# A change to a kernel

A Trainium2 kernel in Tile. Each change is traced through the code before it is run; then its result is given, and at the end why.

## The inputs

From the reference program:

~~~python
D_MODEL = 1024
BATCH = 1
SEQ = 1024
DEPTH = 1
DEC_BATCH = 8
DEC_SEQ = 1
PAST_LEN = 2048
PAGE_SIZE = 128
HEAD_DIM = 64
ATTN_PATTERNS = ((128, 1), (512, 4), (2048, 16))
N_PATTERNS = len(ATTN_PATTERNS)
ATTN_HG = 8
WIN_KEYS = 128
ATTN_QKV = N_PATTERNS * 3 * ATTN_HG * HEAD_DIM
ATTN_OUT = ATTN_HG * HEAD_DIM
ROPE_THETA = 10000.0
ATTN_SCALE = HEAD_DIM ** -0.5
NEG_INF = -1e30
SSD_INNER = D_MODEL
SSD_HEADDIM = 64
SSD_HEADS = SSD_INNER // SSD_HEADDIM
SSD_GROUPS = 2
SSD_HPG = SSD_HEADS // SSD_GROUPS
SSD_STATE = 128
SSD_CONV = 4
SSD_CONV_DIM = SSD_INNER + 2 * SSD_GROUPS * SSD_STATE
SSD_CHUNK = 128
MIX_IN = ATTN_QKV + SSD_INNER + SSD_CONV_DIM + SSD_HEADS
MIX_OUT = ATTN_OUT + SSD_INNER
FFN_HIDDEN = -(-8 * D_MODEL // (3 * 256)) * 256
NORM_EPS = 1e-6
kernel_name = 'hymba_ssd_dilated_swa_decoder_step'
_first_inputs = setup_inputs
_narrow_inputs = setup_inputs
~~~

The reference program's inputs, by name, type and shape:

~~~text
x_prompt: float32 [1, 1024, 1024]
x_sample: float32 [8, 1, 1024]
cache_kv_w128: float32 [1, 8, 128, 2, 8, 64]
cache_kv_w512: float32 [1, 8, 512, 2, 8, 64]
cache_kv_w2048: float32 [1, 8, 2048, 2, 8, 64]
state_conv: float32 [1, 8, 3, 1536]
state_ssm: float32 [1, 8, 16, 64, 128]
norm_mix_pre: float32 [1, 1024]
norm_mix_post: float32 [1, 1024]
norm_ffn_pre: float32 [1, 1024]
norm_ffn_post: float32 [1, 1024]
w_in: float32 [1, 1024, 7184]
w_out: float32 [1, 1536, 1024]
conv_w: float32 [1, 4, 1536]
conv_b: float32 [1, 1536]
dt_bias: float32 [1, 16]
a_log: float32 [1, 16]
d_skip: float32 [1, 16]
ssd_norm_w: float32 [1, 1024]
w_ffn_in: float32 [1, 1024, 5632]
w_ffn_out: float32 [1, 2816, 1024]
~~~

## The kernel

This version passes the check below. Parts that the changes do not touch are left out, as marked.

~~~python
from contextlib import ExitStack, contextmanager
import numpy as np
import concourse.bass as bass
import concourse.tile as tile
from concourse import mybir
F32 = mybir.dt.float32
F32R = mybir.dt.float32r
AF = mybir.ActivationFunctionType
ALU = mybir.AluOpType
AX = mybir.AxisListType
PSUM = bass.MemoryType.PSUM
DRAM = bass.MemoryType.DRAM
P = 128
D = 1024
S = 1024
NB = 8
T = S + NB
KT = D // P
CW = T // 3
CH = [(i * CW, (i + 1) * CW) for i in range(3)]
CL = [(0, 388), (388, 776), (776, T)]
LW = 388
GAP = ((1, 1, 3), (1, 1, 4), (2, 4, 8))
HID = 2816
HT = HID // P
NG = 3
WIN = (128, 512, 2048)
DIL = (1, 4, 16)
PKW = tuple(min(w, S) for w in WIN)
HP = 4
PAST = 2048
EPS = 1e-6
HB = T // 4
CACHE = ((4, 0), (4, 1), (4, 2), (5, 0), (5, 2), (6, 1), (7, 0), (7, 2))
RATE = (0.35, 0.43)
NEG = -1e30
SCALE = 0.125
PC_NORM = 0
PC_CW = PC_NORM + 5 * 8
PC_CB = PC_CW + 48
PC_DS = PC_CB + 12
PC_N = PC_DS + 8
MIX_PRE, MIX_POST, FFN_PRE, FFN_POST, SSD_NORM = range(5)
def trunk(tc, a, o):
# ... lines 45 to 47 left out
    def prio(kind):
        old, tc.cur_priority = tc.cur_priority, ctr[kind]
        yield
        ctr[kind], tc.cur_priority = tc.cur_priority, old
    es = ExitStack()
    def pool(stack, name, bufs=1, space=None, side=None):
        kw = {}
        if space is not None:
            kw["space"] = space
        if side is not None:
            kw["side"] = side
        return stack.enter_context(tc.tile_pool(name=name, bufs=bufs, **kw))
    const = pool(es, "const", side="left")
    rowp = pool(es, "row", 2, side="left")
    actp = pool(es, "act", 16, side="left")
# ... lines 63 to 68 left out
    pst = pool(es, "pst", 1, PSUM)
    psn = pool(es, "psn", 1, PSUM)
    dram = pool(es, "dram", 1, DRAM)
    def dtile(name, shape):
        return dram.tile(shape, F32, name=name)
    def side_ps(name="sp"):
        return pss.tile([P, 512], F32, tag="sp", name=name)
    def att_ps(name="ap"):
        p = {"sps": psa, "nps": psn}.get(name, pst)
        return p.tile([P, 512], F32, tag="ap", name=name)
# ... lines 79 to 96 left out
    def after(ins, first):
        tc.add_manual_dep(ins.ins, first.ins.name,
                          mybir.DependencyInfo(mybir.DependencyClass.Sync, mybir.DependencyReason.DATA),
                          reason="order")
    def behind(ins, prev):
        tc.add_manual_dep(ins.ins, prev.ins.name,
                          mybir.DependencyInfo(mybir.DependencyClass.NoSync, mybir.DependencyReason.DATA),
                          reason="order")
    def next_copy(ins):
        pace[1] += pace[0]
        if copies and pace[1] >= 1:
            pace[1] -= 1
            d, s = copies.pop()
            after(nc.sync.dma_start(out=d, in_=s), ins)
    ident = const.tile([P, P], F32, name="ident")
    ones = const.tile([P, P], F32, name="ones")
    par = const.tile([P, PC_N], F32, name="par")
    dat = const.tile([P, HP * NB], F32, name="dat")
    epst = const.tile([P, 1], F32, name="epst")
    def nw(which, k):
        c = PC_NORM + which * 8 + k
        return par[:, c:c + 1]
    nload = [0]
    def load_w(src, cols, share=False, kind="w"):
        with prio(kind):
            wr = wrp.tile([P, 1024], F32, tag="wr", name="wr")
            wh = whp.tile([P, 1024], F32R, tag="wh", name="wh")
            wl = wlp.tile([P, 1024], F32R, tag="wl", name="wl")
            nc.sync.dma_start(out=wr[:, :cols], in_=src)
            nload[0] += 1
            if nload[0] == 1:
                for q in range(4):
                    qs = slice(q * 256, (q + 1) * 256)
                    nc.gpsimd.tensor_scalar(out=wh[:, qs], in0=wr[:, qs], scalar1=1.0, scalar2=0.0, op0=ALU.mult,
                                            op1=ALU.add)
                    nc.gpsimd.tensor_tensor(out=wl[:, qs], in0=wr[:, qs], in1=wh[:, qs], op=ALU.subtract)
            elif share == 2:
                nc.scalar.copy(wh[:, :cols], wr[:, :cols])
                nc.gpsimd.tensor_tensor(out=wl[:, :cols], in0=wr[:, :cols], in1=wh[:, :cols], op=ALU.subtract)
            elif share and nload[0] % 2:
                nc.scalar.copy(wh[:, :cols], wr[:, :cols])
                nc.vector.tensor_tensor(out=wl[:, :cols], in0=wr[:, :cols], in1=wh[:, :cols], op=ALU.subtract)
            else:
                nc.scalar.copy(wh[:, :cols], wr[:, :cols])
                nc.vector.tensor_tensor(out=wl[:, :cols], in0=wr[:, :cols], in1=wh[:, :cols], op=ALU.subtract)
        return wh, wl
    def unit(ps, w, hs, ls, c, ch=CH):
        wh, wl = w
        c0, c1 = ch[c]
        n = len(hs)
        with prio("main"):
            for k in range(n):
                ws = slice(k * P, (k + 1) * P)
                for j, (x, y) in enumerate(((wh, hs[k]), (wl, hs[k]), (wh, ls[k]))):
                    last = nc.tensor.matmul(ps, x[:, ws], y[:, c0:c1], start=(k == 0 and j == 0),
                                            stop=(k == n - 1 and j == 2))
        return last
    gpools = [psg]
    ngp = [0]
    def gps(name="g", cw=CW):
        q = gpools[ngp[0] % len(gpools)]
        ngp[0] += 1
        if q is psg:
            return q.tile([P, 512], F32, tag="g", name=name)[:, :cw]
        return q.tile([P, 512], F32, tag="sp" if q is pss else "ap", name=name)[:, :cw]
    def gemm(src, cols, hs, ls, evac, cc=(0, 1, 2), share=False, ends=None):
        w = load_w(src, cols, share)
        for c in cc:
            ps = gps()
            last = unit(ps, w, hs, ls, c)
            if ends:
                ends[0][ends[1], c] = last
            with prio("evac"):
                next_copy(evac(c, ps))
        return last
    def rms(src_ps, dst):
        nc.scalar.activation(out=dst, in_=src_ps, func=AF.Sqrt, bias=epst, scale=1.0 / D)
        nc.vector.reciprocal(dst, dst)
# ... lines 175 to 181 left out
    xh = [actp.tile([P, T], F32R, tag="act", name=f"xh{k}") for k in range(KT)]
    xl = [actp.tile([P, T], F32R, tag="act", name=f"xl{k}") for k in range(KT)]
    with ExitStack() as ps0:
        xp = pool(ps0, "xp", 3, side="left")
        sp = pool(ps0, "sqp", 3, side="left")
        for c, (c0, c1) in enumerate(CH):
            xc = xp.tile([P, KT, CW], F32, tag="xc", name="xc")
            with prio("evac"):
                ssq = side_ps("ssq")
                for k in range(KT):
                    nc.sync.dma_start(out=xc[:, k], in_=a["xT"][k, :, c0:c1])
                    sq = sp.tile([P, CW], F32, tag="sq", name="sq")
                    nc.scalar.activation(out=sq, in_=xc[:, k], func=AF.Square)
                    nc.tensor.matmul(ssq[:, :CW], ones, sq, start=(k == 0), stop=(k == KT - 1))
                r = sp.tile([P, CW], F32, tag="r", name="r")
# ... lines 197 to 206 left out
    def scaled(dst, ps, c, r):
        c0, c1 = CH[c]
        return nc.vector.tensor_tensor(out=dst, in0=ps, in1=r[:dst.shape[0], c0:c1], op=ALU.mult)
# ... lines 210 to 233 left out
    cos = rc.tile([P, T], F32, name="cos")
    sin = rc.tile([P, T], F32, name="sin")
    mask = ac.tile([P, 2 * P], F32, name="mask")
    mask2 = ac.tile([P, P], F32, name="mask2")
    dec = [const.tile([P, NG, HP, NB], F32, name=f"dec{i}") for i in range(3)]
    mx = ac.tile([P, NG, 8, 8], F32, name="mx")
    ngm = ac.tile([P, NG, 8, 8], F32, name="ngm")
    den = ac.tile([P, NG, 8, 8], F32, name="den")
# ... lines 242 to 251 left out
    tri = sc.tile([P, P], F32, name="tri")
    dtb = sc.tile([P, 144], F32, name="dtb")
    alog = sc.tile([P, 144], F32, name="alog")
    wdt = rawp.tile([P, KT, 16], F32, tag="raw", name="wdt")
    wdth = sc.tile([P, KT, 32], F32R, name="wdth")
    cst = sc.tile([P, 12, NB, 3], F32, name="cst")
    xd = sc.tile([P, 12, NB], F32, name="xd")
    cd_ = sc.tile([P, 12, NB], F32, name="cdc")
    ct_ = sc.tile([P, 12, NB], F32, name="ctc")
    pcv = sc.tile([P, 12, 3], F32, name="pcv")
# ... lines 262 to 267 left out
    def cw(m, j):
        c = PC_CW + m * 4 + j
        return par[:, c:c + 1]
    for m in range(12):
        xb = swpp.tile([P, 3 + T], F32, tag="swp", name="xb")
        with prio("evac"):
            nc.gpsimd.memset(xb[:, 0:3], 0.0)
        def ev(c, ps, xb=xb):
            c0, c1 = CH[c]
            return nc.scalar.copy(xb[:, 3 + c0:3 + c1], ps)
# ... lines 278 to 290 left out
        with prio("side"):
            cv = rawp.tile([P, T], F32, tag="raw", name="cv")
# ... lines 293 to 307 left out
        def bc8(x):
            return x.unsqueeze(2).to_broadcast([P, 12, NB])
# ... lines 310 to 321 left out
    dtT = rawp.tile([32, T], F32, tag="raw", name="dtT")
    for c, (c0, c1) in enumerate(CH):
        ps = gps("dps")
# ... lines 325 to 336 left out
    def small(name, n=144):
        return sc.tile([P, n], F32, name=name)
    with prio("side"):
# ... lines 340 to 373 left out
        cst_sb = csp.tile([16, 8, P], F32, tag="e", name="cst_sb")
# ... lines 375 to 383 left out
        for i, src in ((0, dt), (1, s1)):
            dex = csp.tile([NB, 16, 64], F32, tag="e", name="dex")
# ... lines 386 to 390 left out
        ddt = sc.tile([P, 2, KT, NB], F32, name="ddt")
        nc.vector.tensor_copy(ddt.rearrange("p i k b -> p (i k b)"), dtp[:, :P])
        dtx = sc.tile([P, KT, NB], F32, name="dtx")
# ... lines 394 to 396 left out
        bcr = sc.tile([32, P], F32, name="bcr")
        nc.vector.tensor_copy(bcr, btp[:32, :P])
        nc.sync.dma_start(out=bcr_d, in_=bcr)
        yd = sc.tile([P, KT, NB], F32, name="yd")
    def ssm_decode(g, hf):
        bs = slice(hf * 4, hf * 4 + 4)
        bcb = []
        for j in (g, 2 + g):
            t = xgp.tile([P, 4, P], F32, tag="xg", name="bd")
# ... lines 406 to 410 left out
        for k in range(g * 4, g * 4 + 4):
            hs = sdp.tile([P, 4, P], F32, tag="xdt", name="hs")
            tm = sdp.tile([P, 4, P], F32, tag="xdd", name="tm", bufs=1)
# ... lines 414 to 422 left out
    hst = sc.tile([P, 2, 512], F32, name="hst")
    def ssd(c, g):
        ts = slice(c * P, (c + 1) * P)
        hc = slice(c * 16 + g * 8, c * 16 + g * 8 + 8)
        def b64(x):
            return x[:, hc].unsqueeze(2).to_broadcast([P, 8, 64])
        def v64(x):
            return x.rearrange("p (h x) -> p h x", h=8)
        xg = xgp.tile([P, 4, P], F32, tag="xg", name="xg")
        nc.sync.dma_start(out=xg, in_=xs_d[g * 4:g * 4 + 4, :, ts].rearrange("q p t -> p q t"))
        bg = xgp.tile([P, 2, P], F32, tag="bg", name="bg")
        nc.sync.dma_start(out=bg, in_=bc_d.rearrange("(i g) p t -> g p i t", g=2)[g][:, :, ts])
        e = csp.tile([P, 8, P], F32, tag="e", name="e")
# ... lines 436 to 441 left out
        xdt = sdp.tile([P, 512], F32, tag="xdt", name="xdt")
        xdd = sdp.tile([P, 512], F32, tag="xdd", name="xdd", bufs=1)
# ... lines 444 to 448 left out
        gm = sdp.tile([P, P], F32, tag="gm", name="gm")
        bt = sdp.tile([P, P], F32, tag="bt", name="bt")
        nc.vector.tensor_tensor(out=gm, in0=gb[:, 0:P], in1=tri, op=ALU.mult)
        nc.scalar.copy(bt, gb[:, P:2 * P])
        if c:
            eb = sdp.tile([P, 4, P], F32, tag="eb", name="eb")
# ... lines 455 to 487 left out
    with prio("side"):
# ... lines 489 to 494 left out
        t8 = sc.tile([P, KT, NB], F32, name="t8")
# ... lines 496 to 500 left out
    def perm(x, g, j):
        if g == 0:
            return x[:, j * P:(j + 1) * P]
        if g == 1:
            r, m = j // 2, j % 2
            return x[:, 0:S].rearrange("p (i r) -> p r i", r=4)[:, r, m * P:(m + 1) * P]
        return x[:, j * P:(j + 1) * P]
    def porder(x, g):
        d = DIL[g]
        if d == 1:
            return x[:, 0:S]
        return x[:, 0:S].rearrange("p (i r) -> p r i", r=d)
    def pview(x, g):
        d = DIL[g]
        if d == 1:
            return x[:, 0:S]
        return x[:, 0:S].rearrange("p (r i) -> p r i", r=d)
    def proj_raw(mt):
        rw = rawp.tile([P, T], F32, tag="raw", name="rw")
        def ev(c, ps, rw=rw):
            c0, c1 = CH[c]
            return nc.scalar.copy(rw[:, c0:c1], ps)
        gemm(a["w_in"][mt], 1024, xh, xl, ev)
        return rw
    def do_v(g, hp):
        rw = proj_raw(g * 12 + 8 + hp)
        with prio("side"):
            nc.sync.dma_start(out=o[f"pv{g}"][hp], in_=rw[:, S - PKW[g]:S])
            nc.vector.tensor_copy(dec[2][:, g, hp], rw[:, S:T])
            vt = vtp.tile([P, 8, P], F32, tag="vt", name="vt")
            if g == 2:
                vp = swpp.tile([P, 3 + T], F32, tag="swp", name="vp")
# ... lines 533 to 541 left out
    def do_qk(g, hp, which):
        rw = proj_raw(g * 12 + 4 * which + hp)
        with prio("side"):
            sw = swpp.tile([P, 3 + T], F32, tag="swp", name="sw")
# ... lines 546 to 551 left out
            qr = qp.tile([P, S], F32, tag="qr", name="qr")
# ... lines 553 to 561 left out
    def attend(g, hp, qr, kr, vt):
        nh = nhp.tile([P, S], F32, tag="nh", name="nh")
        for j in range(8):
# ... lines 565 to 579 left out
            sm = smp.tile([P, 2, 2 * P], F32, tag="sm", name="sm")
# ... lines 581 to 599 left out
            pt = ptp.tile([P, 4, P], F32, tag="pt", name="pt")
# ... lines 601 to 606 left out
                nps = att_ps("nps")
# ... lines 608 to 621 left out
    def pattern(g):
# ... lines 623 to 628 left out
        with prio("side"):
            stt = ac.tile([P, 8, 16], F32, name=f"stt{g}")
# ... lines 631 to 648 left out
    with prio("side"):
        bones = dcp.tile([P, 2], F32, name="bones")
# ... lines 651 to 653 left out
        prod = dcp.tile([P, NG, HP * NB], F32, name="prod")
        sal = dcp.tile([32, 2, NG, 129], F32, name="sal")
    def dec_scores(g):
        nc.vector.tensor_tensor(out=prod[:, g], in0=dec[0][:, g].rearrange("p h b -> p (h b)"),
                                in1=dec[1][:, g].rearrange("p h b -> p (h b)"), op=ALU.mult)
        rows = dcp.tile([NB, 3, 512], F32, tag="rows", name="rows")
# ... lines 660 to 666 left out
        scs = dcp.tile([P, 2, HP, NB], F32, tag="scs", name=f"scs{g}")
        for b in range(NB):
            kt = ckp.tile([P, 512], F32, tag="kv", name="kt")
            nc.sync.dma_start(out=kt, in_=a[f"cache{g}"][b].rearrange("(k r) c -> r k c", r=DIL[g])[0, :, 0:512])
            qb = qbp.tile([P, 512], F32, tag="qb", name="qb")
# ... lines 672 to 689 left out
    with prio("side"):
        dec_scores(2)
        dmx = dcp.tile([32, 2], F32, name="dmx")
        dde = dcp.tile([32, 2], F32, name="dde")
# ... lines 694 to 706 left out
        for g in range(NG):
            pn = dcp.tile([32, 2, 64], F32, name=f"pn{g}")
# ... lines 709 to 715 left out
        dpt = const.tile([P, NG, 2, 32], F32, name="dpt")
        nc.vector.tensor_copy(dpt.rearrange("p g h x -> p (g h x)"), pnp[:, P:P + 192])
        dnv = const.tile([P, NG, HP * NB], F32, name="dnv")
# ... lines 719 to 731 left out
    QT = 256
    cvp = pool(rst, "cvp", 6, side="right")
    ah = cap.tile([P, HP, T], F32R, name="ah")
    al = cap.tile([P, HP, T], F32R, name="al")
    with prio("late"):
        sn = []
        for g in range(NG):
            t = cap.tile([P, 8, 16], F32, name=f"sn{g}")
            nc.sync.dma_start(out=t, in_=st_d[g].rearrange("(n i) f -> i n f", i=P))
            sn.append(t)
        mm = cap.tile([P, 8, 8], F32, name="mm")
        md = cap.tile([P, 8, 8], F32, name="md")
        mt_ = cap.tile([P, 8, 8], F32, name="mt_")
# ... lines 745 to 747 left out
        for g in range(NG):
            t = cap.tile([P, 8, 8], F32, name=f"wg{g}")
            nc.vector.tensor_tensor(out=t, in0=sn[g][:, :, 0:8], in1=mm, op=ALU.subtract)
            nc.scalar.activation(out=t, in_=t, func=AF.Exp, scale=SCALE)
            wg.append(t)
            if g == 0:
                nc.vector.tensor_tensor(out=md, in0=t, in1=sn[g][:, :, 8:16], op=ALU.mult)
# ... lines 755 to 758 left out
        wo = cap.tile([P, NG, 8, 8], F32, name="wo")
        wtp = side_ps("wtp")
        for g in range(NG):
            nc.vector.tensor_tensor(out=wo[:, g].rearrange("p h n -> p n h"), in0=wg[g], in1=md, op=ALU.mult)
            nc.tensor.transpose(wtp[:64, g * P:(g + 1) * P], wo[:, g].rearrange("p h n -> p (h n)"), ident)
        wts = cap.tile([64, NG, P], F32, name="wts")
        nc.scalar.copy(wts.rearrange("r g t -> r (g t)"), wtp[:64, :NG * P])
        nc.sync.dma_start(out=w_d.rearrange("g h (n t) -> (h n) g t", t=P), in_=wts)
        for q in range(S // QT):
            for hp in range(HP):
                qs = slice(q * QT, (q + 1) * QT)
                nt = mgp.tile([P, NG, QT], F32, tag="nt", name="nt")
                nc.sync.dma_start(out=nt, in_=n_d[:, hp, :, qs].rearrange("g p t -> p g t"))
                wt = mgp.tile([P, NG, QT], F32, tag="wt", name="wt")
                for h in range(2):
                    nc.sync.dma_start(out=wt[h * 64:(h + 1) * 64],
                                      in_=w_d[:, 2 * hp + h, qs].unsqueeze(0).to_broadcast([64, NG, QT]))
                nc.gpsimd.tensor_tensor(out=nt, in0=nt, in1=wt, op=ALU.mult)
                nc.vector.tensor_tensor(out=nt[:, 0], in0=nt[:, 0], in1=nt[:, 1], op=ALU.add)
# ... lines 778 to 780 left out
    with prio("side"):
        rt = rowp.tile([P, T], F32, tag="row", name="rt")
        acc = gp.tile([P, T], F32, tag="acc", name="acc", bufs=1)
    yg = []
    zlast, zts = {}, []
    for k in range(KT):
        if k == 4:
            gpools[:] = [psg, pss]
        zt = gp.tile([P, T], F32, tag="zt", name="zt")
        def ev(c, ps, zt=zt):
            c0, c1 = CH[c]
            return nc.scalar.copy(zt[:, c0:c1], ps)
        zts.append(zt)
        gemm(a["w_in"][36 + k], 1024, xh, xl, ev, ends=(zlast, k))
        with prio("side"):
            yt = mixp.tile([P, T], F32, tag="mix", name=f"yg{k}")
            nc.sync.dma_start(out=yt, in_=y_d[k])
        with prio("evac"):
            nc.scalar.activation(out=zt, in_=zt, func=AF.Silu)
            nc.vector.tensor_tensor(out=yt, in0=yt, in1=zt, op=ALU.mult)
            yg.append(yt)
            if k == 0:
                nc.scalar.activation(out=acc, in_=yt, func=AF.Square)
            else:
                nc.scalar.activation(out=zt, in_=yt, func=AF.Square)
                if k < KT - 2:
                    nc.gpsimd.tensor_tensor(out=acc, in0=acc, in1=zt, op=ALU.add)
    with prio("late"):
        sel = cap.tile([P, NB * NB], F32, name="sel")
        nc.vector.memset(sel, 0.0)
        nc.vector.memset(sel[:, 0:NB * NB:NB + 1], 1.0)
        ops = att_ps("nps")
        for b in range(NB):
            vts = []
            for g in range(NG):
                vt = cvp.tile([P, 512], F32, tag="cv", name="cvt")
                nc.sync.dma_start(out=vt, in_=a[f"cache{g}"][b].rearrange("(k r) c -> r k c", r=DIL[g])[0, :, 512:1024])
                pw = dpt[:, g].rearrange("p h (x b) -> p b x h", b=NB)[:, b].unsqueeze(3)
                v4 = vt.rearrange("p (x h d) -> p x h d", x=HP, h=2)
                (nc.gpsimd if g else nc.vector).tensor_tensor(out=v4, in0=v4, in1=pw.to_broadcast([P, HP, 2, 64]),
                                                              op=ALU.mult)
                vts.append(vt)
            nc.vector.tensor_tensor(out=vts[0], in0=vts[0], in1=vts[1], op=ALU.add)
            nc.vector.tensor_tensor(out=vts[0], in0=vts[0], in1=vts[2], op=ALU.add)
            behind(nc.tensor.matmul(ops[:NB], sel[:, b * NB:(b + 1) * NB], vts[0], start=(b == 0), stop=(b == NB - 1)),
                   zlast[CACHE[b]])
        osb = cvp.tile([NB, 512], F32, tag="cv", name="osb")
        nc.scalar.copy(osb, ops[:NB])
        otp = att_ps("nps")
        for hp in range(HP):
            nc.tensor.transpose(otp[:, hp * NB:(hp + 1) * NB], osb[:, hp * P:(hp + 1) * P], ident[:NB, :NB])
# ... lines 832 to 840 left out
    with prio("evac"):
        for k in range(KT):
            sh.append(actp.tile([P, T], F32R, tag="act", name=f"sh{k}"))
            sl.append(actp.tile([P, T], F32R, tag="act", name=f"sl{k}"))
        for cs_ in (slice(0, 2 * CW), slice(2 * CW, T)):
            for k in range(KT):
                hi, lo = sh[k][:, cs_], sl[k][:, cs_]
                nc.scalar.activation(out=hi, in_=yg[k][:, cs_], func=AF.Copy, scale=nw(SSD_NORM, k))
                nc.vector.scalar_tensor_tensor(out=lo, in0=yg[k][:, cs_], scalar=nw(SSD_NORM, k), in1=hi,
                                               op0=ALU.mult, op1=ALU.subtract)
    gpools.append(psa)
    ngp[0] = 0
    mix = [mixp.tile([P, T], F32, tag="mix", name=f"mix{m}") for m in range(KT)]
    def ssm_ev(m):
        return lambda c, ps: scaled(mix[m][:, CH[c][0]:CH[c][1]], ps, c, rt)
    def ssm_w(m, share=False):
        return load_w(a["w_out"][m][:, 512:1536], 1024, share)
    ws = [ssm_w(m) for m in range(2)]
    pq = [[gps() for c in range(2)] for m in range(2)]
    with prio("main"):
        for k in range(KT):
            for m in range(2):
                for j in range(3):
                    for c in range(2):
                        ins = nc.tensor.matmul(pq[m][c], ws[m][j == 1][:, k * P:(k + 1) * P],
                                         (sl if j == 2 else sh)[k][:, CH[c][0]:CH[c][1]],
                                         start=(k == 0 and j == 0), stop=(k == KT - 1 and j == 2))
                        if (k, m, j, c) == (3, 1, 2, 1):
                            middle = ins
    with prio("evac"):
        for c, (c0, c1) in enumerate(CH):
            sp_ = att_ps("ptp")
            behind(nc.tensor.matmul(sp_[:, :CW], ones, acc[:, c0:c1], start=True, stop=False), middle)
            for i in (KT - 2, KT - 1):
                nc.tensor.matmul(sp_[:, :CW], ones, zts[i][:, c0:c1], start=False, stop=(i == KT - 1))
            rms(sp_[:, :CW], rt[:, c0:c1])
    gst.close()
    np_ = pool(mst, "np", 2, side="left")
    with prio("evac"):
        for m in range(2):
# ... lines 881 to 887 left out
    def load_pair(m, keep):
        with prio("w"):
            if keep:
                wh = (rowp.tile([P, T], F32R, tag="row", name=f"wah{m}")[:, :1024] if m
                      else wrs.tile([P, 1024], F32R, name=f"wah{m}"))
                wl = wrs.tile([P, 1024], F32R, name=f"wal{m}")
            else:
                wh = whp.tile([P, 1024], F32R, tag="wh", name="wh")
                wl = wlp.tile([P, 1024], F32R, tag="wl", name="wl")
            wr = wrp.tile([P, 1024], F32, tag="wr", name="wr")
# ... lines 898 to 903 left out
    fh = [actp.tile([P, T], F32R, tag="act", name=f"fh{k}") for k in range(KT)]
    fl = [actp.tile([P, T], F32R, tag="act", name=f"fl{k}") for k in range(KT)]
    silu = []
    def stat(x, first, acc, prev=None):
        if first:
            ins = nc.scalar.activation(out=acc, in_=x, func=AF.Square)
            if prev is not None:
                behind(ins, prev)
        else:
            sq = np_.tile([P, T], F32, tag="fs", name="sq", bufs=2)[:, :CW]
            nc.scalar.activation(out=sq, in_=x, func=AF.Square)
            nc.vector.tensor_tensor(out=acc, in0=acc, in1=sq, op=ALU.add)
    def finish(acc, dst, cw=CW, prev=None):
        sp_ = side_ps("nps")
        ins = nc.tensor.matmul(sp_[:, :cw], ones, acc, start=True, stop=True)
        if prev is not None:
            behind(ins, prev)
        rms(sp_[:, :cw], dst)
    class Norms:
        def __init__(self, c):
            self.c0, self.c1 = CH[c]
            self.acc = np_.tile([P, CW], F32, tag="nacc", name="nacc")
        def part(self, m, ps):
            mv = mix[m][:, self.c0:self.c1]
            r = nc.vector.tensor_tensor(out=mv, in0=mv, in1=ps, op=ALU.add)
            stat(mv, m == 0, self.acc)
            return r
        def first(self, prev):
            c0, c1 = self.c0, self.c1
            with prio("evac"):
                r = np_.tile([P, CW], F32, tag="nr", name="nr", bufs=1)
                finish(self.acc, r, prev=prev)
                self.r = r
        def resid(self, prev):
            c0, c1 = self.c0, self.c1
            with prio("evac"):
                r = self.r
                self.acc = np_.tile([P, CW], F32, tag="nacc", name="nacc2")
                self.h = []
                for i in range(3):
                    n = min(3, KT - 3 * i)
                    x = np_.tile([P, 3, CW], F32, tag="xr", name="xr", bufs=3)
                    nc.sync.dma_start(out=x[:, :n], in_=a["xT"][3 * i:3 * i + n, :, c0:c1].rearrange("k p t -> p k t"))
                    self.h += [x[:, j] for j in range(n)]
                    for m in range(3 * i, 3 * i + n):
                        mv, h = mix[m][:, c0:c1], self.h[m]
                        nc.vector.tensor_tensor(out=mv, in0=mv, in1=r, op=ALU.mult)
                        nc.vector.scalar_tensor_tensor(out=h, in0=mv, scalar=nw(MIX_POST, m), in1=h, op0=ALU.mult,
                                                       op1=ALU.add)
                        stat(h, m == 0, self.acc, silu[-1] if silu and m == 0 else None)
                    nc.sync.dma_start(out=h_d[3 * i:3 * i + n, :, c0:c1].rearrange("k p t -> p k t"), in_=x[:, :n])
        def second(self, prev):
            c0, c1 = self.c0, self.c1
            with prio("evac"):
                r = np_.tile([P, CW], F32, tag="nr", name="nr2", bufs=1)
                finish(self.acc, r, prev=prev)
                for m in range(KT):
                    mv = mix[m][:, c0:c1]
                    nc.vector.scalar_tensor_tensor(out=mv, in0=self.h[m], scalar=nw(FFN_PRE, m), in1=r, op0=ALU.mult,
                                                   op1=ALU.mult)
                    nc.scalar.copy(fh[m][:, c0:c1], mv)
                    self.end = nc.vector.tensor_tensor(out=fl[m][:, c0:c1], in0=mv, in1=fh[m][:, c0:c1], op=ALU.subtract)
    ahead = []
    def step(last, n=1):
        ahead[:] = [(k - n, f) for k, f in ahead]
        while ahead and ahead[0][0] <= 0:
            ahead.pop(0)[1](last)
    def att_part(c):
        nm = Norms(c)
        for m in range(KT):
            if m % 2 == 0:
                pair = kept[m] if m in kept else load_pair(m, False)
            ps = gps()
            last = unit(ps, [x[:, (m % 2) * 512:(m % 2 + 1) * 512] for x in pair], ahs, als, c)
            with prio("evac"):
                nm.part(m, ps)
            step(last, .5)
        ahead.extend(zip(GAP[c], (nm.first, nm.resid, nm.second)))
        return nm
# ... lines 983 to 988 left out
    fst = ExitStack()
    tx = pool(fst, "tx", 12, side="right")
    def far_weights(q):
        with prio("w"):
            wr = wrp.tile([P, 1024], F32, tag="wr", name="wr")
            wh = tx.tile([P, T], F32R, tag="tx", name="wxh")[:, :1024]
            wl = tx.tile([P, T], F32R, tag="tx", name="wxl")[:, :1024]
            nc.sync.dma_start(out=wr, in_=a["w_fin"][q])
            nc.scalar.copy(wh, wr)
            nc.vector.tensor_tensor(out=wl, in0=wr, in1=wh, op=ALU.subtract)
        return wh, wl
    def plain(t, c, w):
        c0, c1 = CH[c]
        pg = gps("pg")
        unit(pg, w[0], fh, fl, c)
        pu = gps("pu")
        last = unit(pu, w[1], fh, fl, c)
        with prio("evac"):
            s = np_.tile([P, T], F32, tag="fs", name="fs", bufs=2)[:, :CW]
            silu.append(nc.scalar.activation(out=s, in_=pg, func=AF.Silu))
            next_copy(nc.vector.tensor_tensor(out=s, in0=s, in1=pu, op=ALU.mult))
            nc.sync.dma_start(out=hid_d[t][:, c0:c1], in_=s)
        step(last, 2)
    half = {}
    def x_raw(s):
        a0 = 2 * s * HB
        A, B = slice(a0, a0 + HB), slice(a0 + HB, a0 + 2 * HB)
        half[s, "b11"] = [(fh[k][:, A], fl[k][:, A]) for k in range(4)]
        half[s, "b21"] = [(fh[4 + k][:, A], fl[4 + k][:, A]) for k in range(4)]
        half[s, "b22"] = [(fh[4 + k][:, B], fl[4 + k][:, B]) for k in range(4)]
    def x_sums(s):
        a0 = 2 * s * HB
        A, B = slice(a0, a0 + HB), slice(a0 + HB, a0 + 2 * HB)
        def split(name, ks, cols):
            hi = tx.tile([P, T], F32R, tag="tx", name=f"x{name}h").rearrange("p (k t) -> p k t", k=4)
            lo = tx.tile([P, T], F32R, tag="tx", name=f"x{name}l").rearrange("p (k t) -> p k t", k=4)
            for k in range(4):
                x = mix[ks + k][:, cols]
                nc.scalar.copy(hi[:, k], x)
                nc.vector.tensor_tensor(out=lo[:, k], in0=x, in1=hi[:, k], op=ALU.subtract)
            half[s, name] = [(hi[:, k], lo[:, k]) for k in range(4)]
# ... lines 1030 to 1039 left out
    def x_last(s):
        a0 = 2 * s * HB
        A, B = slice(a0, a0 + HB), slice(a0 + HB, a0 + 2 * HB)
        with prio("evac"):
            for k in range(4):
                nc.scalar.copy(fh[k][:, B], mix[k][:, A])
                nc.vector.tensor_tensor(out=fl[k][:, B], in0=mix[k][:, A], in1=fh[k][:, B], op=ALU.subtract)
        half[s, "t1"] = [(fh[k][:, B], fl[k][:, B]) for k in range(4)]
# ... lines 1048 to 1051 left out
    def w_blocks(t):
        res = {}
        with prio("w"):
            g = wrp.tile([P, 1024], F32, tag="wr", name="wg")
            nc.sync.dma_start(out=g, in_=a["w_fin"][t])
            u = wrp.tile([P, 1024], F32, tag="wr", name="wu")
            nc.sync.dma_start(out=u, in_=a["w_fin"][HT + t])
            sa = rowp.tile([P, T], F32, tag="row", name="sa")
            sb = rowp.tile([P, T], F32, tag="row", name="sb")
            a11, a12, a21, a22 = g[:, :512], g[:, 512:], u[:, :512], u[:, 512:]
            s1, s2, s3, s4 = sa[:, :512], sa[:, 512:1024], sb[:, :512], sb[:, 512:1024]
            def slot():
                p, tag = wslots[nws[0] % len(wslots)]
                nws[0] += 1
                return p.tile([P, 1024 if p in (whp, wlp) else T], F32R, tag=tag, name="wsl")
            def split(n0, n1, x):
                wh, wl = slot(), slot()
                nc.scalar.copy(wh[:, :1024], x)
                nc.vector.tensor_tensor(out=wl[:, :1024], in0=x, in1=wh[:, :1024], op=ALU.subtract)
                res[n0] = (wh[:, :512], wl[:, :512])
                res[n1] = (wh[:, 512:1024], wl[:, 512:1024])
            def sub(dst, x, y):
                nc.vector.tensor_tensor(out=dst, in0=x, in1=y, op=ALU.subtract)
# ... lines 1075 to 1083 left out
            nc.vector.tensor_tensor(out=w[:, 512:1024], in0=a22, in1=w[:, :512], op=ALU.subtract)
            res["t4"] = (w[:, :512], w[:, 512:1024])
        return res
    def blocks(t, s, w):
        def prod(name):
            q, tag = banks[nbk[0] % 8]
            nbk[0] += 1
            ps = q.tile([P, 512], F32, tag=tag, name="fb")[:, :HB]
            wh, wl = w[name]
            with prio("main"):
                for k, (hi, lo) in enumerate(half[s, name]):
                    ks = slice(k * P, (k + 1) * P)
                    for j, (x, y) in enumerate(((wh, hi), (wl, hi), (wh, lo))):
                        nc.tensor.matmul(ps, x[:, ks], y, start=(k == 0 and j == 0), stop=(k == 3 and j == 2))
            return ps
        def add(dst, x, y):
            return nc.vector.tensor_tensor(out=dst, in0=x, in1=y, op=ALU.add)
        p = np_.tile([P, 4, HB], F32, tag="xr", name="fp", bufs=3)
        o_ = np_.tile([P, 4, HB], F32, tag="fs", name="fo", bufs=2)
# ... lines 1103 to 1124 left out
        with prio("evac"):
            next_copy(add(up[:, 0], u3, b))
            nc.scalar.activation(out=gate, in_=gate, func=AF.Silu)
            nc.vector.tensor_tensor(out=up, in0=up, in1=gate, op=ALU.mult)
            nc.sync.dma_start(out=hid_d[t][:, 2 * s * HB:(2 * s + 2) * HB], in_=up.rearrange("p i t -> p (i t)"))
    groups = [(0, 6), (6, 12), (12, 18), (18, 22)]
    hid = {}
    hslots = [(tx, "tx")] * 12 + [(actp, "act")] * 16
    nhs = [0]
    def hid_load(t):
        with prio("w"):
            hr = (rowp.tile([P, T], F32, tag="row", name="hr") if t < 2
                  else np_.tile([P, T], F32, tag="xr", name="hr", bufs=3))
            nc.sync.dma_start(out=hr, in_=hid_d[t])
            res = []
            for i in range(2):
                p, tag = hslots[nhs[0] % 28]
                nhs[0] += 1
                res.append(p.tile([P, T], F32R, tag=tag, name=f"h{'hl'[i]}{t}"))
            nc.scalar.copy(res[0], hr)
            nc.vector.tensor_tensor(out=res[1], in0=hr, in1=res[0], op=ALU.subtract)
        hid[t] = res
    def ffn_out(gi):
        t0, t1 = groups[gi]
# ... lines 1149 to 1151 left out
        if gi < len(groups) - 1:
            for m in range(KT):
                def ev(c, ps, m=m):
                    c0, c1 = CH[c]
                    if gi == 0:
                        return nc.scalar.copy(fac[m][:, c0:c1], ps)
                    return nc.vector.tensor_tensor(out=fac[m][:, c0:c1], in0=fac[m][:, c0:c1], in1=ps, op=ALU.add)
                gemm(a["w_fout"][m][:, t0 * P:t1 * P], n, hs, ls, ev)
            return
        res = []
        for m in range(KT):
            with prio("w"):
                if m % 2 == 0:
                    wr = wrp.tile([P, 1024], F32, tag="wr", name="wr")
                    nc.sync.dma_start(out=wr.rearrange("p (m x) -> p m x", m=2),
                                      in_=a["w_fout"][m:m + 2, :, t0 * P:t1 * P].rearrange("m p x -> p m x"))
                wt = actp.tile([P, T], F32R, tag="act", name=f"ow{m}")
                wh, wl, src = wt[:, 0:n], wt[:, n:2 * n], wr[:, m % 2 * n:(m % 2 + 1) * n]
                nc.scalar.copy(wh, src)
                nc.gpsimd.tensor_tensor(out=wl, in0=src, in1=wh, op=ALU.subtract)
            res.append((wh, wl))
        hres = []
        with prio("side"):
            for m in range(KT):
                h = tx.tile([P, T], F32, tag="tx", name=f"hres{m}")
                nc.sync.dma_start(out=h, in_=h_d[m])
                hres.append(h)
        acct = np_.tile([P, T], F32, tag="xr", name="facc", bufs=3)
        accs = [acct[:, c0:c1] for c0, c1 in CL]
        summed = [None]
        def ev(m, c, ps):
            c0, c1 = CL[c]
            fv, acc = fac[m][:, c0:c1], accs[c][:, :c1 - c0]
            r = nc.vector.tensor_tensor(out=fv, in0=fv, in1=ps, op=ALU.add)
            if m == 0:
                nc.scalar.activation(out=acc, in_=fv, func=AF.Square)
            else:
                sq = np_.tile([P, T], F32, tag="fs", name="fsq", bufs=2)
                nc.scalar.activation(out=sq[:, :c1 - c0], in_=fv, func=AF.Square)
                summed[0] = nc.vector.tensor_tensor(out=acc, in0=acc, in1=sq[:, :c1 - c0], op=ALU.add)
            nc.scalar.activation(out=fv, in_=fv, func=AF.Copy, scale=nw(FFN_POST, m))
            return r
        def out_unit(m, c, w):
            ps = gps(cw=CL[c][1] - CL[c][0])
            last = unit(ps, w, hs, ls, c, CL)
            with prio("evac"):
                next_copy(ev(m, c, ps))
            return last
        def put(c, m, r, prev=None):
            c0, c1 = CL[c]
            fv = fac[m][:, c0:c1]
            ins = nc.vector.tensor_tensor(out=fv, in0=fv, in1=r, op=ALU.mult)
            if prev is not None:
                behind(ins, prev)
            if c < 2:
                nc.vector.tensor_tensor(out=fv, in0=fv, in1=hres[m][:, c0:c1], op=ALU.add)
                nc.sync.dma_start(out=o["yT"][m, :, c0:c1], in_=fv)
                return
            n = c1 - c0
            two = fac[m - m % 2][:, 0:2 * n].rearrange("p (i t) -> p i t", i=2)
            nc.vector.tensor_tensor(out=two[:, m % 2], in0=fv, in1=hres[m][:, c0:c1], op=ALU.add)
            if m % 2:
                nc.sync.dma_start(out=o["yT"][m - 1:m + 1, :, c0:c1].rearrange("k p t -> p k t"), in_=two)
        r = None
        for c, (c0, c1) in enumerate(CL):
            for m in range(KT):
                last = out_unit(m, c, res[m])
                if c and m == 1:
                    with prio("evac"):
                        p0, p1 = CL[c - 1]
                        r = rowp.tile([P, T], F32, tag="row", name="fr")[:, :p1 - p0]
                        finish(accs[c - 1][:, :p1 - p0], r, p1 - p0, prev=last)
                if c and m > 1:
                    with prio("evac"):
                        for i in ((m - 2,) if m < KT - 1 else (m - 2, m - 1, m)):
                            put(c - 1, i, r, summed[0])
        with prio("evac"):
            r = rowp.tile([P, T], F32, tag="row", name="fr")[:, :c1 - c0]
            finish(accs[c][:, :c1 - c0], r, c1 - c0)
            for m in range(KT):
                put(c, m, r)
# ... lines 1233 to 1236 left out
    for t in range(3):
        for c in range(2):
            plain(t, c, pw[t])
    assert not ahead
    for s in range(2):
        x_raw(s)
# ... lines 1243 to 1256 left out
    fac = [mixp.tile([P, T], F32, tag="mix", name=f"fac{m}") for m in range(KT)]
    for gi, (t0, t1) in enumerate(groups):
        for t in range(t0, t1):
            hid_load(t)
# ... lines 1261 to 1284 left out
def laid_out(inp):
# ... lines 1286 to 1295 left out
    cols = [f[n][0].reshape(KT, P).T for n in
            ("norm_mix_pre", "norm_mix_post", "norm_ffn_pre", "norm_ffn_post", "ssd_norm_w")]
    cols.append(f["conv_w"][0].reshape(4, 12, P).transpose(2, 1, 0).reshape(P, 48))
    cols.append(f["conv_b"][0].reshape(12, P).T)
    cols.append(np.repeat(f["d_skip"][0], 64).reshape(KT, P).T)
    r["par"] = np.concatenate(cols, axis=1)
    r["dtb"] = np.broadcast_to(np.tile(f["dt_bias"][0], 9)[None], (P, 144))
    r["alog"] = np.broadcast_to(np.tile(f["a_log"][0], 9)[None], (P, 144))
# ... lines 1304 to 1309 left out
OUTS = {"yT": (KT, P, T), "pconv": (P, 12, 3), "sconv": (P, 12, NB, 3), "pssm": (P, 1024), "sssm": (NB, 1024, P)}
# ... lines 1311 to 1314 left out
def outputs(r):
    y = r["yT"].reshape(D, T).T
    res = [np.ascontiguousarray(y[:S]).reshape(1, S, D), np.ascontiguousarray(y[S:]).reshape(NB, 1, D)]
    for g in range(NG):
        w = PKW[g]
# ... lines 1320 to 1323 left out
        kv = np.stack([k.T.reshape(w, 8, 64), v.T.reshape(w, 8, 64)], axis=1)
        res.append(np.ascontiguousarray(kv)[None, None])
    res.append(np.ascontiguousarray(r["pconv"].transpose(2, 1, 0)).reshape(1, 1, 3, 1536))
    res.append(np.ascontiguousarray(r["pssm"].T).reshape(1, 1, 16, 64, P))
    for g in range(NG):
        res.append(r[f"skv{g}"].reshape(1, NB, WIN[g], 2, 8, 64))
    res.append(np.ascontiguousarray(r["sconv"].transpose(2, 3, 1, 0)).reshape(1, NB, 3, 1536))
    res.append(r["sssm"].reshape(1, NB, 16, 64, P))
    return tuple(res)
def kernel(**inputs):
    import concourse.bacc as _bacc
    from concourse.bass_utils import run_bass_kernel_spmd as _run
    arrays = laid_out(inputs)
    nc = _bacc.Bacc("TRN2", target_bir_lowering=False, num_devices=1)
    a = {k: nc.dram_tensor(f"in_{k}", v.shape, F32, kind="ExternalInput").ap() for k, v in arrays.items()}
    o = {k: nc.dram_tensor(f"out_{k}", s, F32, kind="ExternalOutput").ap() for k, s in OUTS.items()}
    with tile.TileContext(nc, schedule_with_timeline_sim=True) as tc:
        trunk(tc, a, o)
    r = _run(nc, [{f"in_{k}": v for k, v in arrays.items()}], core_ids=[0])
    return outputs({k: r.results[0][f"out_{k}"] for k in OUTS})
~~~

## The check

Each version is built for the chip and then run in the instruction-level simulator with its race detector on. The run must end, and the outputs must be finite and agree with the reference within bounds. A version can fail by a data race, a semaphore race, a deadlock, NaN or inf, wrong values, a read of memory that it has not written, or a refusal by the build. The simulator fills memory that was never written with NaN and refuses most reads of bytes that still belong to an earlier tile. Tile gives a tile its slot at its first write; tiles of one tag take their slots in the order in which the code first writes them, while other ready work may be reordered; a deadlock over slots is found when the kernel is built.

## Change 1, to the kernel above

~~~diff
--- before.py
+++ after.py
@@ -1178,12 +1178,26 @@
                 hres.append(h)
         acct = np_.tile([P, T], F32, tag="xr", name="facc", bufs=3)
         accs = [acct[:, c0:c1] for c0, c1 in CL]
+        def np2(i):
+            return actp.tile([P, T], F32, tag="act", name=f"two{i}")[:, 0:2 * n2].rearrange("p (i t) -> p i t", i=2)
         summed = [None]
+        sums = []
+        n2 = CL[2][1] - CL[2][0]
+        two = [np2(i) for i in range(4)]
+        hsq = []
         def ev(m, c, ps):
             c0, c1 = CL[c]
             fv, acc = fac[m][:, c0:c1], accs[c][:, :c1 - c0]
-            r = nc.vector.tensor_tensor(out=fv, in0=fv, in1=ps, op=ALU.add)
-            if m == 0:
+            if c == 2:
+                fv = two[m // 2][:, m % 2]
+            r = nc.vector.tensor_tensor(out=fv, in0=fac[m][:, c0:c1], in1=ps, op=ALU.add)
+            if c == 2 and m >= KT // 2:
+                if not hsq:
+                    hsq.append(np_.tile([P, T], F32, tag="fs", name="hsq", bufs=2))
+                sq = hsq[0][:, m % 4 * n2:(m % 4 + 1) * n2]
+                nc.scalar.activation(out=sq, in_=fv, func=AF.Square)
+                sums.append(sq)
+            elif m == 0:
                 nc.scalar.activation(out=acc, in_=fv, func=AF.Square)
             else:
                 sq = np_.tile([P, T], F32, tag="fs", name="fsq", bufs=2)
@@ -1203,19 +1217,20 @@
             ins = nc.vector.tensor_tensor(out=fv, in0=fv, in1=r, op=ALU.mult)
             if prev is not None:
                 behind(ins, prev)
-            if c < 2:
-                nc.vector.tensor_tensor(out=fv, in0=fv, in1=hres[m][:, c0:c1], op=ALU.add)
-                nc.sync.dma_start(out=o["yT"][m, :, c0:c1], in_=fv)
-                return
-            n = c1 - c0
-            two = fac[m - m % 2][:, 0:2 * n].rearrange("p (i t) -> p i t", i=2)
-            nc.vector.tensor_tensor(out=two[:, m % 2], in0=fv, in1=hres[m][:, c0:c1], op=ALU.add)
-            if m % 2:
-                nc.sync.dma_start(out=o["yT"][m - 1:m + 1, :, c0:c1].rearrange("k p t -> p k t"), in_=two)
+            nc.vector.tensor_tensor(out=fv, in0=fv, in1=hres[m][:, c0:c1], op=ALU.add)
+            nc.sync.dma_start(out=o["yT"][m, :, c0:c1], in_=fv)
+        def put2(i, r):
+            c0, c1 = CL[2]
+            t = two[i]
+            nc.vector.tensor_tensor(out=t, in0=t, in1=r.unsqueeze(1).to_broadcast([P, 2, n2]), op=ALU.mult)
+            for j in range(2):
+                nc.vector.tensor_tensor(out=t[:, j], in0=t[:, j], in1=hres[2 * i + j][:, c0:c1], op=ALU.add)
+            nc.sync.dma_start(out=o["yT"][2 * i:2 * i + 2, :, c0:c1].rearrange("k p t -> p k t"), in_=t)
         r = None
+        lasts = {}
         for c, (c0, c1) in enumerate(CL):
             for m in range(KT):
-                last = out_unit(m, c, res[m])
+                last = lasts[m] = out_unit(m, c, res[m])
                 if c and m == 1:
                     with prio("evac"):
                         p0, p1 = CL[c - 1]
@@ -1226,10 +1241,15 @@
                         for i in ((m - 2,) if m < KT - 1 else (m - 2, m - 1, m)):
                             put(c - 1, i, r, summed[0])
         with prio("evac"):
-            r = rowp.tile([P, T], F32, tag="row", name="fr")[:, :c1 - c0]
-            finish(accs[c][:, :c1 - c0], r, c1 - c0)
-            for m in range(KT):
-                put(c, m, r)
+            r = rowp.tile([P, T], F32, tag="row", name="fr")[:, :n2]
+            sp_ = side_ps("nps")
+            parts = [(accs[c][:, :n2], lasts[5]), (sums[0], lasts[6]), (sums[1], lasts[6]), (sums[2], lasts[7]),
+                     (sums[3], lasts[7])]
+            for i, (x, prev) in enumerate(parts):
+                behind(nc.tensor.matmul(sp_[:, :n2], ones, x, start=(i == 0), stop=(i == 4)), prev)
+            rms(sp_[:, :n2], r)
+            for i in range(4):
+                put2(i, r)
     pace[0] = RATE[1]
     gpools.extend((pst, psn))
     pw = [(load_w(a["w_fin"][0], 1024), load_w(a["w_fin"][HT], 1024))]
~~~

### Trace

1. The diff, hunk by hunk.
 - Setup: `np2`, `n2`, four `two{i}` tiles in pool `actp` tag "act", lists `sums` and `hsq`.
 - `ev`: for c == 2 the evacuated sum goes to `two[m // 2][:, m % 2]` instead of in place in `fac`; for m >= 4 the squares go to slices of one `hsq` tile, tag "fs".
 - `put`: its c == 2 branch is removed. `put2` multiplies, adds the residual and stores a pair.
 - Loop: `lasts[m]` records each unit's last matmul.
 - Tail: `finish` is replaced by five accumulating matmuls into one `side_ps` bank, then `rms`, then four `put2` calls.

2. Names and shapes. `np2` mentions `n2` in its body and is defined before it, but is called only in `two = [np2(i) ...]`, after `n2 = CL[2][1] - CL[2][0]` = 1032 - 776 = 256. Each view is `[:, 0:512]` of a [P, 1032] tile, rearranged to [P, 2, 256]. `two[m // 2]` runs over 0..3 for m 0..7. The width fits and the names resolve.

3. Can "act" hold four more tiles? `actp` has 16 slots. `hslots` is 12 "tx" followed by 16 "act", and `nhs` advances by two per hidden tile.
 - t = 0..5 takes counts 0..11, all tx.
 - t = 6..13 takes 12..27, the first 16 act tiles.
 - t = 14..19 takes 28..39, tx again.
 - t = 20, 21 takes 40..43, four act tiles.
 - The last `ffn_out` then makes `ow0`..`ow7`, eight act tiles.
 - The new `two0`..`two3` are four more.
 At the end 4 + 8 + 4 = 16 are live together, exactly the slot count.

4. Could the wait for those slots close a cycle? `two0` is first written at c = 2, m = 0. In act order it is tile 28 counted from zero, so at least 13 of the earlier tiles must have been freed. Tiles 0..15 belong to t = 6..13, read by groups (6,12) and (12,18). Their last readers are those groups' matmuls, whose results reach `fac` through `fac + ps`, which the last group's `ev` must read anyway. None of those readers needs a `two` tile. The `ow` tiles and t20/t21 stay alive through c = 2 but need no slot that `two` holds. The tx side has four tiles for t18/t19 and eight `hres`, total 12, untouched. Lines 1149 to 1151 and 1261 to 1284 are left out; no printed line adds another act tile here.

5. Data flow of `ev` at c = 2. `r = tensor_tensor(out=fv, in0=fac[m][:, c0:c1], in1=ps)` reads `fac` columns 776..1031, written by groups 0 to 2.
 - m = 0: `elif m == 0` writes `acc` = square.
 - m = 1..3: the else branch takes an `fsq` and adds to `acc`.
 - m = 4: `hsq` is created and slice 0:256 is written.
 - m = 7: slice 768:1024, inside 1032.
 `fv` is then scaled in place by `nw(FFN_POST, m)` after the square. Every m is counted once: 0..3 in `acc`, 4..7 in `sums`. The operands are one PSUM and one SBUF input on VectorE, and SBUF input and output on ScalarE; all are legal.

6. Tag "fs" has two slots. Does holding `hsq` starve anyone? Its first write comes after the m = 3 `fsq`; with m = 3's tile still live it waits for m = 2's tile, released by that `acc` add. For m = 4..7 no further `fsq` is made. The holder therefore blocks no later "fs" tile. Its size equals [P, 1032], the size of `fo` (4 × 258).

7. Interleaved `put(1, i, r, summed[0])` at c = 2. At m = 2 `summed[0]` is the m = 2 add; at m = 3 the m = 3 add; from m = 4 to 7 it stays m = 3's add. Each `behind` points backward to an already written VectorE instruction, so no cycle arises. `put(1, ...)` touches `fac` columns 388..775. The c = 2 results no longer overwrite `fac` columns 0:512, so the old write-after-DMA wait disappears together with the write that needed it.

8. Does the removed `c < 2` test leave an uncovered case? `put` is called only with `c - 1` equal to 0 or 1; at m = 7 it covers 5, 6 and 7. The c = 2 range is covered by `put2(0..3)`. All eight row blocks and all three column ranges of yT are stored once.

9. The PSUM accumulation. `lasts` is rewritten for each c, so after the loop it holds c = 2 instructions. The five parts have `start` at i = 0 and `stop` at i = 4, each writing `sp_[:, :256]`, one KiB in one bank. The suspicion is that another group's first matmul clears this bank's bits while the group is open. The Trainium skill's PSUM page says a `first_mm` clears the bits over its whole 2 KiB bank in the quadrants written. `side_ps` gives a tile padded to a full bank, and two live tiles never share a bank, so main units at m = 6 and 7 clear only their own.

10. Could the open group hold a bank that m = 7 needs? `sp_` shares tag "sp" with `gps` tiles drawn from `pss`. In code order every such `gps` tile precedes `sp_`, so all have been first written before `sp_` gets a slot. Part 4 waits for m = 7's square, whose bank is taken already or comes from another pool. The edges `lasts[5]`, `lasts[6]`, `lasts[7]` point back to PE instructions that do not depend on `sp_`. No circle exists.

11. Are the matmul inputs ready? `behind` is only an ordering edge; it does not supply the data wait. The tracked read after write on `acct` and on `hsq` does: part 0 reads `accs[2]` after m = 3's add, and parts 1..4 each read a slice that ScalarE wrote. `ones` and all inputs are F32, matching `finish`. `rms` reads `sp_` after part 4, since it overlaps all five writes.

12. `put2`. `r.unsqueeze(1).to_broadcast([P, 2, n2])` repeats [P, 256] over the middle dimension with the partition step intact. It multiplies both halves, each fully written and scaled before. Each half then adds `hres[2i + j][:, 776:1032]`, loaded full width. SBUF inputs start at partition 0, so no differing quadrants occur. The DMA pairs [P, 2, 256] with `yT[2i:2i+2]` rearranged to p, k, t, the same shape, and waits for both tracked adds. The third `fr` tile reuses the row slot of c = 0's `fr`, whose readers finish independently.

13. Weighing. Nothing unwritten is read: columns 512..1031 of `two` and 1024..1031 of `hsq` are never touched. Sums differ from before only in fp32 order. The riskiest new access is the first write of `two0` into a full act tag; it closes with `hslots = [(tx, "tx")] * 12 + [(actp, "act")] * 16`, which leaves exactly four slots beside the final hidden tiles and `ow`. The forecast is a pass, with remaining doubt in the left-out loop tail.

Verdict before the run: it passes the check (chance of passing: 90 in 100).

### Result

The version passed the check. It also gave the right result on a Trainium2 chip.

## Why change 1 passed

A near version deadlocked:

~~~text
DeadlockException: Deadlock detected!
Tile two0_17894 (needed by I-18230, InstTensorTensor from kernel.py::1193) is waiting for a slot of tag 'tx' of pool 'tx' (bufs=12); all of that tag's slots are held by hh18_17823, hh19_17829, hl18_17824, hl19_17830, hres0_17877, hres1_17879, hres2_17881, hres3_17883, hres4_17885, hres5_17887, hres6_17889, hres7_17891.
Tile g_18300 (needed by I-18301, InstMatmult from kernel.py::151) is waiting for a slot of tag 'ap' of pool 'pst' (bufs=1); all of that tag's slots are held by g_18217.
Tile g_18320 (needed by I-18321, InstMatmult from kernel.py::151) is waiting for a slot of tag 'ap' of pool 'psn' (bufs=1); all of that tag's slots are held by g_18234.
[cut]
~~~

From that version to this one:

~~~diff
--- before.py
+++ after.py
@@ -1180,5 +1180,5 @@
         accs = [acct[:, c0:c1] for c0, c1 in CL]
         def np2(i):
-            return tx.tile([P, T], F32, tag="tx", name=f"two{i}")[:, 0:2 * n2].rearrange("p (i t) -> p i t", i=2)
+            return actp.tile([P, T], F32, tag="act", name=f"two{i}")[:, 0:2 * n2].rearrange("p (i t) -> p i t", i=2)
         summed = [None]
         sums = []
~~~

The tightest place is the slots for `two0` to `two3`. Each is first written by `ev` at c = 2, while the last group's hidden tiles and the `ow` weights of the units still to come are needed.

In "act" the count is at most 4 hidden tiles (t = 20, 21), 8 `ow` tiles and 4 `two` tiles: 16, the size of `actp`. The line `return actp.tile([P, T], F32, tag="act", ...)` keeps it right. The other 16 hidden tiles of "act" belong to t = 6..13, and their matmuls feed `fac`, which `ev` needs anyway.

The near version took the same tiles from `tx`. The message lists its 12 holders: `hh18`, `hh19`, `hl18`, `hl19` and `hres0` to `hres7`. The hidden tiles are read by every unit up to the last one of c = 2, and every `hres` is read by `put2`, which itself reads `two`. No holder can leave before `two0` has a slot. `g_18217` and `g_18234` then stay in `pst` and `psn`, likely because their evacuations are the blocked instruction or sit behind it; the later units that would release the hidden tiles wait for those banks.

The deciding rule comes from the message and the stated check: a tile waits for a slot of its tag until a holder is released.

The simulator and the chip run both passed.

The trace in hindsight. The forecast was right. Steps 3 and 4 decided it: 4 + 8 + 4 = 16 in "act", and 4 + 8 = 12 in "tx" with no room left. The near version's message confirms the second count name by name. Steps 3 and 4 overstate one thing: the 16 "act" tiles are not all live together, and the `ow` tiles do not all stay alive through c = 2, because `ow{m}` is last read by unit m of c = 2, before `ev` evacuates that unit. Sixteen is an upper bound, so the forecast is not harmed. Step 4, and the doubt kept in step 13, rested on the left-out lines of `ffn_out` and of the loop at the end; the build's success settles that no unseen "act" tile closes a cycle in this version. The right result on the chip settles the five-part PSUM sum for that run.

To carry over. When a change adds tiles to a shared tag, count the tiles still needed at the first write of each new one, and check whether any holder's last reader depends on the new tile. A pool that is full of such holders deadlocks at build.
